# A change to a kernel

A Trainium2 kernel in Tile for eight cores. Each change is traced through the code before it is run; then its result is given, and at the end why.

## The inputs

From the reference program:

~~~python
D_MODEL = 1024
BATCH = 1
SEQ = 1024
DEPTH = 1
CONV_WIDTH = D_MODEL // 2
CONV_K = 3
N_HEADS = 4
HEAD_DIM = D_MODEL // 16
V_DIM = 2 * HEAD_DIM
ATTN_WIDTH = N_HEADS * V_DIM
N_BRANCH = 2
D_FF = 4 * D_MODEL
Q_BLOCK = 128
EPS = 1e-6
IN_WIDTH = 3 * CONV_WIDTH + 3 * ATTN_WIDTH + N_BRANCH * D_MODEL
kernel_name = "hybrid_shortconv_diffattn_alibi_encoder"
_drawn_inputs = setup_float32
def setup_float32(seed: int = 0) -> dict:
    key = jax.random.key(0)
    ks = jax.random.split(key, 12)
    f32 = jnp.float32
    n = lambda k, shp: jax.random.normal(k, shp, dtype=f32)
    return {
        "x": n(ks[0], (BATCH, SEQ, D_MODEL)),
        "w_in": n(ks[1], (DEPTH, D_MODEL, IN_WIDTH)) * D_MODEL ** -0.5,
        "b_gate": 0.01 * n(ks[2], (DEPTH, N_BRANCH, D_MODEL)),
        "conv_w": n(ks[3], (DEPTH, CONV_K, CONV_WIDTH)) * CONV_K ** -0.5,
        "w_conv_out": n(ks[4], (DEPTH, CONV_WIDTH, D_MODEL)) * CONV_WIDTH ** -0.5,
        "lambda_qk": 0.1 * n(ks[5], (DEPTH, 4, HEAD_DIM)),
        "subln_g": 1.0 + 0.02 * n(ks[6], (DEPTH, V_DIM)),
        "w_attn_out": n(ks[7], (DEPTH, ATTN_WIDTH, D_MODEL)) * ATTN_WIDTH ** -0.5,
        "w_o": n(ks[8], (DEPTH, D_MODEL, D_MODEL)) * D_MODEL ** -0.5,
        "norm_g": 1.0 + 0.02 * n(ks[9], (DEPTH, 4, D_MODEL)),
        "w_ff1": n(ks[10], (DEPTH, D_MODEL, D_FF)) * D_MODEL ** -0.5,
        "w_ff2": n(ks[11], (DEPTH, D_FF, D_MODEL)) * D_FF ** -0.5,
    }
def setup_float32(seed=0):
    import zlib
    import numpy as np
    out = dict(_drawn_inputs(seed))
    spreads = {}
    factors = {'b_gate': 8.0, 'subln_g': 5.575}
    for name, (base, spread) in spreads.items():
        noise = np.random.default_rng([zlib.crc32(name.encode()), seed]).standard_normal(out[name].shape)
        drawn = base * np.exp(spread * noise) if base else spread * noise
        out[name] = __import__('jax').numpy.asarray(drawn.astype(out[name].dtype))
    for name, factor in factors.items():
        out[name] = (out[name] * factor).astype(out[name].dtype)
    return out
def setup_inputs():
    return {k: jnp.asarray(v).astype(jnp.bfloat16) for k, v in setup_float32(0).items()}
~~~

## The kernel

This version passes the check below.

~~~python
import numpy as np
import ml_dtypes
import concourse.bass as bass
from concourse import mybir
from concourse.replica_groups import (
    CoreAddress,
    get_dma_mask_from_physical,
    logical_to_physical_core_id,
)
BF = mybir.dt.bfloat16
F32 = mybir.dt.float32
AF = mybir.ActivationFunctionType
ALU = mybir.AluOpType
AX = mybir.AxisListType
DEPTH = 4
GROUPS = [list(range(8))]
NH = 4
EPS = 1e-6
def input_shard_spec():
    return {}
def _tables():
    bf = ml_dtypes.bfloat16
    ident = np.eye(128, dtype=np.float32).astype(bf)
    qaug = np.zeros((33, 1024), np.float32)
    kaug = np.zeros((NH, 33, 1024), np.float32)
    kaug[:, 32, :] = 1.0
    dd = np.zeros((NH, 128, 128), np.float32)
    a = np.arange(128, dtype=np.float32)
    for r in range(8):
        sl = slice(r * 128, (r + 1) * 128)
        qaug[3 * r, sl] = 1.0
        qaug[3 * r + 1, sl] = 1.0
        qaug[3 * r + 2, sl] = a
    for h in range(NH):
        s = 2.0 ** (-8.0 * (h + 1) / NH)
        dd[h] = -s * np.abs(a[:, None] - a[None, :])
        for r in range(8):
            for kb in range(8):
                if r == kb:
                    continue
                sg = 1.0 if r > kb else -1.0
                sl = slice(kb * 128, (kb + 1) * 128)
                kaug[h, 3 * r, sl] = sg * s * a
                kaug[h, 3 * r + 1, sl] = sg * s * 128.0 * (kb - r)
                kaug[h, 3 * r + 2, sl] = -sg * s
    return ident, qaug.astype(bf), kaug.astype(bf), dd.astype(bf)
def kernel(tc, ins, outs):
    nc = tc.nc
    x, out = ins["x"][0], outs[0][0]
    w_in, b_gate, conv_w = ins["w_in"][0], ins["b_gate"][0], ins["conv_w"][0]
    w_co, lqk, subg = ins["w_conv_out"][0], ins["lambda_qk"][0], ins["subln_g"]
    w_ao, w_o, ng = ins["w_attn_out"][0], ins["w_o"][0], ins["norm_g"][0]
    w1, w2 = ins["w_ff1"][0], ins["w_ff2"][0]
    ident_np, qaug_np, kaug_np, dd_np = _tables()
    ident_d = nc.inline_tensor(ident_np, name="identtab")
    qaug_d = nc.inline_tensor(qaug_np, name="qaugtab")
    kaug_d = nc.inline_tensor(kaug_np.reshape(NH * 33, 1024), name="kaugtab")
    q_ = np.arange(128)
    pair_d = nc.inline_tensor((q_[:, None] % 64 == q_[None, :] % 64).astype(np.float32), name="pairtab")
    dd_d = nc.inline_tensor(dd_np.reshape(NH * 128, 128), name="ddtab")
    V, S, G, T, Y = nc.vector, nc.scalar, nc.gpsimd, nc.tensor, nc.sync
    ET = mybir.EngineType
    from contextlib import ExitStack
    with ExitStack() as st:
        cst = st.enter_context(tc.sbuf_pool(name="cst", bufs=1))
        big = st.enter_context(tc.sbuf_pool(name="big", bufs=1))
        wts = st.enter_context(tc.sbuf_pool(name="wts", bufs=1))
        act = st.enter_context(tc.sbuf_pool(name="act", bufs=1))
        wk = st.enter_context(tc.sbuf_pool(name="wk", bufs=2))
        pmm = st.enter_context(tc.psum_pool(name="pmm", bufs=5))
        ptr = st.enter_context(tc.psum_pool(name="ptr", bufs=3))
        def mmt(name="mm"):
            return pmm.tile([128, 512], F32, name=name, tag="mm")
        def trt(name="tr"):
            return ptr.tile([128, 1024], BF, name=name, tag="tr")
        def act_t(name="ac"):
            return ptr.tile([128, 512], F32, name=name, tag="tr")
        zr = act.tile([128, 4, 128], BF, name="zr")
        gr = [act.tile([128, 8, 128], BF, name=f"gr{n}") for n in range(2)]
        orv = act.tile([128, 8, 128], BF, name="orv")
        uT = [big.tile([128, 4, 8, 128], BF, name=f"uT{h}", tag=f"b{2 + h}") for h in range(2)]
        ccm = tc.collective(
            replica_groups=GROUPS, shared_outs=[zr[:], gr[0][:], gr[1][:], orv[:], uT[1][:]], sems=5)
        cc = ccm.__enter__()
        st.enter_context(tc.manual_schedule(engines={ET.PE, ET.SP, ET.Activation, ET.DVE, ET.Pool}))
        xr = big.tile([128, 4, 1024], BF, name="xr", tag="b0")
        xown = big.tile([128, 1024], BF, name="xown", tag="b1")
        uown = act.tile([128, 8, 128], BF, name="uown", tag="t4")
        def load_x(i):
            if i < 4:
                Y.dma_start(out=xr[:, i, :], in_=x[i * 128:(i + 1) * 128, :])
            else:
                Y.dma_start(out=xown[:], in_=x[bass.ds((pid & 3) * 128 + 512, 128), :])
        load_x(0)
        pid = Y.partition_id()
        head = pid // 2
        win = wts.tile([128, 8, 704], BF, name="win", tag="win")
        w_in_v = w_in.rearrange("(t p) c -> p t c", p=128)
        bases = {0: 1536, 64: 2048, 256: 512, 320: 0, 384: 1024}
        def load_w(c0):
            Y.dma_start(out=win[:, :, c0:c0 + 64], in_=w_in_v[:, :, bass.ds(pid * 64 + bases[c0], 64)])
        def load_wg(n):
            Y.dma_start(out=win[:, :, 448 + n * 128:576 + n * 128],
                        in_=w_in_v[:, :, bass.ds(pid * 128 + 3072 + n * 1024, 128)])
        g0 = cst.tile([128, 8], BF, name="g0")
        ident = cst.tile([128, 128], BF, name="ident")
        S.dma_start(out=ident[:], in_=ident_d[:, :])
        g0r = cst.tile([8, 128], BF, name="g0r")
        S.dma_start(out=g0r[:], in_=ng[0, :].rearrange("(t p) -> t p", p=128))
        load_x(4)
        load_w(0)
        load_w(64)
        load_x(1)
        load_x(2)
        load_x(3)
        Y.dma_start(out=win[:, :, 128:256], in_=w_in_v[:, :, bass.ds(head * 128 + 2560, 128)])
        kT = act.tile([128, 1024], BF, name="kT", tag="t2")
        qT = act.tile([128, 1024], BF, name="qT", tag="t1")
        Y.dma_start(out=qT[64:97, :], in_=qaug_d[:, :])
        Y.dma_start(out=kT[64:97, :], in_=kaug_d[bass.ds(head * 33, 33), :])
        ddt = cst.tile([128, 128], BF, name="ddt")
        Y.dma_start(out=ddt[:], in_=dd_d[bass.ds(head * 128, 128), :])
        load_wg(0)
        load_w(320)
        load_w(384)
        load_w(256)
        bgb = cst.tile([128, 2], BF, name="bgb")
        Y.dma_start(out=bgb[:], in_=b_gate[:, bass.ds(pid * 128, 128)].rearrange("n p -> p n"))
        cwb = cst.tile([128, 3], BF, name="cwb")
        for hf in range(2):
            Y.dma_start(out=cwb[hf * 64:(hf + 1) * 64, :],
                        in_=conv_w[:, bass.ds(pid * 64, 64)].rearrange("n p -> p n"))
        load_wg(1)
        lqb = cst.tile([128, 4, 64], BF, name="lqb")
        sgb = cst.tile([128, 1], BF, name="sgb")
        Y.dma_start(out=lqb[:].rearrange("p a b -> p (a b)"),
                    in_=lqk.flatten().unsqueeze(0).broadcast_to([128, 256]))
        Y.dma_start(out=sgb[:], in_=subg.rearrange("o p -> p o"))
        xo = act.tile([128, 1024], BF, name="xo")
        pairt = cst.tile([128, 128], F32, name="pairt")
        gb3 = cst.tile([128, 512], BF, name="gb3")
        gb = [cst.tile([128, 1024], BF, name=f"gb{gi}") for gi in (1, 2)]
        wco = wts.tile([128, 4, 1024], BF, name="wco")
        wao = wts.tile([128, 4, 1024], BF, name="wao")
        wo = wts.tile([128, 8, 1024], BF, name="wo", tag="wo")
        w1t = [wts.tile([128, 8, 512], BF, name=f"w1_{c}", tag=f"w1_{c}") for c in range(8)]
        wcov = w_co.rearrange("(r t q) c -> t r q c", t=4, q=16)
        waov = w_ao.rearrange("(t p) c -> p t c", p=128)
        wov = w_o.rearrange("(t p) c -> p t c", p=128)
        w1v = w1.rearrange("(t p) c -> p t c", p=128)
        w2v = w2.rearrange("(t p) c -> p t c", p=128)
        flight = []
        def paced(o, i):
            d = Y.dma_start(out=o, in_=i)
            if len(flight) >= DEPTH:
                tc.add_manual_dep(d.ins, flight[-DEPTH].ins.name,
                                  mybir.DependencyInfo(mybir.DependencyClass.Sync,
                                                       mybir.DependencyReason.DATA), reason="pace")
            flight.append(d)
        half = cst.tile([128, 1], F32, name="half")
        V.memset(half[:], -0.5)
        inner = act.tile([128, 514], BF, name="inner", tag="t9")
        hcs = act.tile([128, 512], BF, name="hcs")
        V.memset(hcs[:], 0.0)
        warm0 = mmt("warm0")
        for t in range(11):
            T.matmul(warm0[:], hcs[:, 0:128], hcs[:], start=True, stop=True)
        V.memset(inner[0:64, 0:1], 0.0)
        V.memset(inner[64:128, 513:514], 0.0)
        vt = act.tile([128, 8, 130], BF, name="vt", tag="t7")
        V.memset(vt[:, :, 128:130], 1.0)
        def rstd_of(ms_, n, name):
            r = wk.tile([128, n], F32, name=name, tag="rstr", bufs=4)
            t = wk.tile([128, n], F32, name=name + "t", tag="rst")
            G.tensor_scalar(t[:], ms_, EPS, None, ALU.add)
            G.tensor_tensor(r[:], t[:], half[:].broadcast_to([128, n]), ALU.pow)
            return r
        g0f = cst.tile([128, 8], F32, name="g0f")
        def fold(c0, n, ks=range(8)):
            for kt in ks:
                V.tensor_scalar(win[:, kt, c0:c0 + n], win[:, kt, c0:c0 + n], g0f[:, kt:kt + 1], None, ALU.mult)
        sqj = act.tile([128, 1024], BF, name="sqj")
        def x_tile(i):
            return xr[:, i, :] if i < 4 else xown[:]
        def x_stat(i):
            ssq = wk.tile([128, 1], F32, name="ssq", tag="ssq", bufs=4)
            S.activation(sqj[:], x_tile(i), AF.Square, scale=1.0 / 32, accum_out=ssq[:])
            return rstd_of(ssq[:], 1, "rx")
        def x_scale(i, r):
            V.tensor_scalar(x_tile(i), x_tile(i), r[:], None, ALU.mult)
        def x_tr(i):
            xt = x_tile(i)
            p = trt()
            for kt in range(8):
                T.transpose(p[:, kt * 128:(kt + 1) * 128], xt[:, kt * 128:(kt + 1) * 128], ident[:])
            dst = uT[0][:, i] if i < 4 else uown[:]
            V.tensor_copy(dst.rearrange("p k r -> p (k r)"), p[:])
        def proj_mm(p, c0, hf, ts=slice(0, 4), ks=range(8)):
            for kt in ks:
                T.matmul(p[:, ts.start * 128:ts.stop * 128].rearrange("p (j r) -> p j r", r=128),
                         win[:, kt, c0:c0 + 128], uT[hf][:, ts, kt, :], start=(kt == 0), stop=(kt == 7))
        def qk_evac(p, hf):
            sl = slice(hf * 512, (hf + 1) * 512)
            S.activation(qT[0:64, sl], p[0:64, :], AF.Copy, scale=0.125)
            V.tensor_copy(kT[0:64, sl], p[64:128, :])
        def v_mm(p, i):
            hf, t = divmod(i, 4)
            for kt in range(8):
                m = T.matmul(p[:, t * 128:(t + 1) * 128], uT[hf][:, t, kt, :],
                             win[:, kt, 128:256], start=(kt == 0), stop=(kt == 7))
            return m
        def v_evac(p, hf):
            S.activation(vt[:, hf * 4:(hf + 1) * 4, 0:128], p[:].rearrange("p (t c) -> p t c", t=4), AF.Copy)
        def conv_mm(p, c0, ks=range(8)):
            for kt in ks:
                for hf in range(2):
                    T.matmul(p[hf * 64:(hf + 1) * 64, :].rearrange("p (j r) -> p j r", r=128),
                             win[:, kt, c0:c0 + 64], uT[hf][:, :, kt, :],
                             start=(kt == 0), stop=(kt == 7))
        gT = [act.tile([128, 8, 128], BF, name=f"gT{n}") for n in range(2)]
        bgs = cst.tile([128, 2], F32, name="bgs")
        def gate_evac(p, n, hf):
            S.activation(gT[n][:, hf * 4:(hf + 1) * 4, :].rearrange("p a b -> p (a b)"), p[:],
                         AF.Tanh, scale=0.5, bias=bgs[:, n:n + 1])
        def gate_mm(p, n, hf, ks=range(8)):
            return proj_mm(p, 448 + n * 128, hf, ks=ks)
        pq = [mmt(f"pq{hf}") for hf in range(2)]
        pv_ = [mmt(f"pv{hf}") for hf in range(2)]
        rs = {}
        def fold_pool(c0, n, ks=slice(0, 8)):
            m = ks.stop - ks.start
            G.tensor_tensor(win[:, ks, c0:c0 + n], win[:, ks, c0:c0 + n],
                            g0[:, ks].unsqueeze(2).broadcast_to([128, m, n]), ALU.mult)
        def member(arm, r):
            return logical_to_physical_core_id(arm.logical - arm.logical % 8 + r, arm.node_id_4)
        order = [0, 4, 1, 2, 3]
        for i in order[:4]:
            rs[i] = x_stat(i)
        x_scale(0, rs[0])
        pg0 = trt("g0t")
        T.transpose(pg0[:, 0:8], g0r[:], ident[0:8, 0:8])
        x_scale(4, rs[4])
        x_tr(0)
        x_tr(4)
        for arm in tc.SwitchCoreId([ET.Pool], n=128):
            me = arm.logical % 8
            peers = [me // 4 * 4 + j for j in range(4)]
            total = 0
            for r in peers:
                peer = member(arm, r)
                to = CoreAddress.from_physical(peer)
                cc.remote_dma(uT[1][:, me % 4], uown[:], remote_sem=cc.sems[4], pid=to.pnc, routing_id=to.rid,
                              dma_engine_mask=get_dma_mask_from_physical(arm.pa.phys, peer))
                total += bin(get_dma_mask_from_physical(peer, arm.pa.phys)).count("1")
            cc.wait_inc(cc.sems[4], total, acquire=[uT[1][:]])
        V.tensor_copy(g0[:], pg0[:, 0:8])
        V.tensor_copy(g0f[:], g0[:])
        fold(0, 128)
        proj_mm(pq[0], 0, 0, slice(0, 1))
        x_scale(1, rs[1])
        x_tr(1)
        rs[3] = x_stat(3)
        x_scale(2, rs[2])
        proj_mm(pq[0], 0, 0, slice(1, 2))
        x_tr(2)
        fold(128, 128)
        v_mm(pv_[0], 0)
        proj_mm(pq[0], 0, 0, slice(2, 3))
        x_scale(3, rs[3])
        x_tr(3)
        v_mm(pv_[0], 1)
        v_mm(pv_[0], 2)
        proj_mm(pq[0], 0, 0, slice(3, 4))
        v_mm(pv_[0], 3)
        qk_evac(pq[0], 0)
        v_evac(pv_[0], 0)
        fold_pool(448, 128)
        V.tensor_scalar(bgs[:], bgb[:], 0.5, None, ALU.mult)
        pg = mmt("pg")
        gate_mm(pg, 0, 0)
        gate_evac(pg, 0, 0)
        proj_mm(pq[1], 0, 1)
        qk_evac(pq[1], 1)
        for i in range(4, 8):
            v_mm(pv_[1], i)
        v_evac(pv_[1], 1)
        fold_pool(320, 128)
        fold_pool(256, 64)
        fold_pool(576, 128)
        cws = cst.tile([128, 3], F32, name="cws")
        V.tensor_copy(cws[:], cwb[:])
        w2t = [None] * 8
        def load_w2(c):
            if c < 6:
                t = big.tile([128, 4, 1024], BF, name=f"w2_{c}", tag=f"b{c}")
            else:
                t = wts.tile([128, 4, 1024], BF, name=f"w2_{c}", tag=f"w1_{c - 6}")
            w2t[c] = t
            for k in range(4):
                paced(t[:, k, :], w2v[:, c * 4 + k, :])
        pT = [big.tile([128, 8, 512], BF, name=f"pT{hf}", tag=f"b{4 + hf}") for hf in range(2)]
        for gi in (1, 2):
            paced(gb[gi - 1][:], ng[gi, :].unsqueeze(0).broadcast_to([128, 1024]))
        Y.dma_start(out=pairt[:], in_=pair_d[:, :])
        for n in range(2):
            Y.dma_start(out=gb3[n * 64:(n + 1) * 64, :],
                        in_=ng[3, n * 512:(n + 1) * 512].unsqueeze(0).broadcast_to([64, 512]))
        paced(xo[:], x[bass.ds(pid * 128, 128), :])
        for t in range(4):
            paced(wco[:, t, :], wcov[t])
        for t in range(4):
            paced(wao[:, t, :], waov[:, t, :])
        for t in range(8):
            paced(wo[:, t, :], wov[:, t, :])
        for c in range(8):
            for k in range(4):
                paced(w1t[c][:, 2 * k:2 * k + 2, :], w1v[:, 2 * k:2 * k + 2, c * 512:(c + 1) * 512])
        load_w2(0)
        load_w2(1)
        mx = act.tile([128, 8, 2], F32, name="mx")
        mneg = act.tile([128, 8], BF, name="mneg")
        def s1(qb):
            for kh in range(2):
                p = mmt("s1")
                inb = (qb // 4 == kh)
                mm = T.matmul(p[:], qT[0:88, qb * 128:(qb + 1) * 128], kT[0:88, kh * 512:(kh + 1) * 512],
                              start=True, stop=not inb)
                if inb:
                    c = (qb % 4) * 128
                    mm = T.matmul(p[:, c:c + 128], ident[:], ddt[:], start=False, stop=True)
                V.reduce_max(mx[:, qb, kh:kh + 1], p[:], axis=AX.X)
            return mm
        def mrow(hf):
            sl = slice(hf * 4, hf * 4 + 4)
            V.tensor_reduce(mneg[:, sl], mx[:, sl, :], AX.X, ALU.max, negate=True)
            p = mmt("mr")
            for t in range(4):
                qb = hf * 4 + t
                T.matmul(p[:, t * 128:(t + 1) * 128], mneg[:, qb:qb + 1].broadcast_to([128, 128]),
                         ident[:], start=True, stop=True)
            S.activation(qT[96:97, hf * 512:hf * 512 + 256], p[96:97, 0:256], AF.Copy)
            V.tensor_copy(qT[96:97, hf * 512 + 256:(hf + 1) * 512], p[96:97, 256:512])
        def s2(hf, kbs):
            for kb in kbs:
                p = mmt("s2")
                inb = (kb // 4 == hf)
                mm = T.matmul(p[:], kT[0:97, kb * 128:(kb + 1) * 128], qT[0:97, hf * 512:(hf + 1) * 512],
                              start=True, stop=not inb)
                if inb:
                    c = (kb % 4) * 128
                    mm = T.matmul(p[:, c:c + 128], ident[:], ddt[:], start=False, stop=True)
                S.activation(pT[hf][:, kb, :], p[:], AF.Exp)
            return mm
        osend = act.tile([128, 8, 128], BF, name="osend")
        def pv(qb):
            hf, t = divmod(qb, 4)
            po = act_t("po")
            for kb in range(8):
                mm = T.matmul(po[:, 0:130], pT[hf][:, kb, t * 128:(t + 1) * 128], vt[:, kb, :],
                              start=(kb == 0), stop=(kb == 7))
            rl = wk.tile([128, 1], F32, name="rl", tag="rl")
            V.reciprocal(rl[:], po[:, 128:129])
            V.tensor_scalar(osend[:, qb, :], po[:, 0:128], rl[:], None, ALU.mult)
            return mm
        g12 = act.tile([128, 1024], BF, name="g12", tag="t6")
        xg2 = act.tile([128, 1024], BF, name="xg2")
        G.tensor_scalar(gb[0][:], gb[0][:], 0.5, None, ALU.mult)
        G.tensor_tensor(g12[:], gb[0][:], gb[1][:], ALU.mult)
        G.tensor_tensor(xg2[:], xo[:], gb[1][:], ALU.mult)
        s1(0)
        s1(1)
        ph = mmt("ph")
        conv_mm(ph, 320, range(0, 4))
        s1(2)
        conv_mm(ph, 320, range(4, 8))
        S.activation(hcs[:], ph[:], AF.Copy)
        s1(3)
        ph = mmt("ph")
        conv_mm(ph, 384, range(0, 4))
        s1(4)
        conv_mm(ph, 384, range(4, 8))
        mrow(0)
        s1(5)
        V.tensor_tensor(inner[:, 1:513], hcs[:], ph[:], ALU.mult)
        V.tensor_copy(inner[0:64, 513:514], inner[64:128, 1:2])
        V.tensor_copy(inner[64:128, 0:1], inner[0:64, 512:513])
        s2(0, range(0, 2))
        pb = mmt("pb")
        conv_mm(pb, 256, range(0, 4))
        s1(6)
        s2(0, range(2, 4))
        conv_mm(pb, 256, range(4, 8))
        bcs = act.tile([128, 512], BF, name="bcs", tag="t3")
        S.activation(bcs[:], pb[:], AF.Copy)
        s1(7)
        s2(0, range(4, 8))
        mrow(1)
        cv = [act.tile([128, 512], F32, name=f"cv{i}", tag=f"hb{i}") for i in range(2)]
        zT = act.tile([64, 8, 128], BF, name="zT", tag="t8")
        G.tensor_scalar(cv[0][:], inner[:, 0:512], cws[:, 0:1], None, ALU.mult)
        for t in range(1, 3):
            G.tensor_scalar(cv[1][:], inner[:, t:t + 512], cws[:, t:t + 1], None, ALU.mult)
            G.tensor_tensor(cv[0][:], cv[0][:], cv[1][:], ALU.add)
        for hf in range(2):
            sl = slice(hf * 64, (hf + 1) * 64)
            G.tensor_tensor(zT[:, hf * 4:(hf + 1) * 4, :].rearrange("p a b -> p (a b)"), cv[0][sl, :], bcs[sl, :],
                            ALU.mult)
        inc = cc.remote_dma_broadcast_einops(zr[:], zT[:].rearrange("p s f -> p (s f)"),
                                             remote_sem=cc.sems[0],
                                             rearrange="R (t q) (S f) -> S (R q) t f", sizes={"t": 4, "q": 16})
        cc.wait_inc(cc.sems[0], inc, acquire=[zr[:]])
        pv(0)
        pv(1)
        s2(1, range(0, 2))
        pv(2)
        s2(1, range(2, 4))
        pv(3)
        sgs = cst.tile([128, 1], F32, name="sgs")
        V.tensor_scalar(sgs[:], sgb[:], 0.8, None, ALU.mult)
        lp = cst.tile([128, 2, 64], F32, name="lp")
        V.tensor_tensor(lp[:], lqb[:, 0::2, :], lqb[:, 1::2, :], ALU.mult)
        ls = cst.tile([128, 2], F32, name="ls")
        V.reduce_sum(ls[:], lp[:], axis=AX.X)
        le = cst.tile([128, 2], F32, name="le")
        S.activation(le[:], ls[:], AF.Exp)
        neglam = cst.tile([128, 1], F32, name="neglam")
        V.scalar_tensor_tensor(neglam[:], le[:, 1:2], -0.2, le[:, 0:1], ALU.add, ALU.subtract)
        s2(1, range(4, 6))
        s2(1, range(6, 8))
        pg = mmt("pg")
        gate_mm(pg, 0, 1)
        gate_evac(pg, 0, 1)
        inc = cc.remote_dma_broadcast_einops(gr[0][:], gT[0][:], remote_sem=cc.sems[1],
                                             rearrange="R p S f -> S p R f")
        cc.wait_inc(cc.sems[1], inc, acquire=[gr[0][:]])
        for qb in range(4, 8):
            pv(qb)
        inc = cc.remote_dma_broadcast_einops(orv[:], osend[:], remote_sem=cc.sems[3],
                                             rearrange="R p S f -> S p R f")
        cc.wait_inc(cc.sems[3], inc, acquire=[orv[:]])
        for hf in range(2):
            pg = mmt("pg")
            gate_mm(pg, 1, hf)
            gate_evac(pg, 1, hf)
        pyc = [mmt(f"yc{hh}") for hh in range(2)]
        def y_conv(hh):
            for c4 in range(4):
                c = hh * 4 + c4
                for t in range(4):
                    T.matmul(pyc[hh][:, c4 * 128:(c4 + 1) * 128], wco[:, t, c * 128:(c + 1) * 128], zr[:, t, :],
                             start=(t == 0), stop=(t == 3))
        y_conv(0)
        for c in range(2, 6):
            load_w2(c)
        ovw = orv[:].rearrange("p (h j) f -> p h j f", j=2)
        oc = act.tile([128, 4, 128], BF, name="oc")
        V.scalar_tensor_tensor(oc[:], ovw[:, :, 1, :], neglam[:], ovw[:, :, 0, :], ALU.mult, ALU.add)
        osq = act.tile([128, 4, 128], BF, name="osq")
        oss = act.tile([128, 4], F32, name="oss")
        for h in range(4):
            V.scalar_tensor_tensor(osq[:, h, :], oc[:, h, :], 1.0 / 128, oc[:, h, :], ALU.mult, ALU.mult,
                                   accum_out=oss[:, h:h + 1])
        orr = rstd_of(oss[:], 4, "orr")
        inc = cc.remote_dma_broadcast_einops(gr[1][:], gT[1][:], remote_sem=cc.sems[2],
                                             rearrange="R p S f -> S p R f")
        cc.wait_inc(cc.sems[2], inc, acquire=[gr[1][:]])
        ccm.__exit__(None, None, None)
        y_conv(1)
        pt = trt("ot")
        for h in range(4):
            V.tensor_scalar(oc[:, h, :], oc[:, h, :], orr[:, h:h + 1], None, ALU.mult)
            T.transpose(pt[:, h * 128:(h + 1) * 128], oc[:, h, :], ident[:])
        oT = act.tile([128, 4, 128], BF, name="oT")
        V.tensor_scalar(oT[:].rearrange("p a b -> p (a b)"), pt[:, 0:512], sgs[:], None, ALU.mult)
        mg0 = act.tile([128, 8, 128], BF, name="mg0", tag="t8")
        for hh in range(2):
            V.scalar_tensor_tensor(mg0[:, hh * 4:(hh + 1) * 4, :], gr[0][:, hh * 4:(hh + 1) * 4, :], 1.0,
                                   pyc[hh][:].rearrange("p (c f) -> p c f", c=4), ALU.add, ALU.mult)
        mg1 = act.tile([128, 8, 128], BF, name="mg1", tag="t1")
        mg = act.tile([128, 8, 128], BF, name="mg", tag="t2")
        for hh in range(2):
            p = mmt("ya")
            for c4 in range(4):
                c = hh * 4 + c4
                for t in range(4):
                    T.matmul(p[:, c4 * 128:(c4 + 1) * 128], wao[:, t, c * 128:(c + 1) * 128], oT[:, t, :],
                             start=(t == 0), stop=(t == 3))
            sl = slice(hh * 4, (hh + 1) * 4)
            V.scalar_tensor_tensor(mg1[:, sl, :], gr[1][:, sl, :], 1.0,
                                   p[:].rearrange("p (c f) -> p c f", c=4), ALU.add, ALU.mult)
            V.tensor_tensor(mg[:, sl, :], mg0[:, sl, :], mg1[:, sl, :], ALU.add)
        cols = [(0, 512), (512, 384), (896, 128)]
        mp = [act_t("mp0"), act_t("mp1"), mmt("mp2")]
        for t in range(4):
            for n in (0, 1):
                a, w = cols[n]
                T.matmul(mp[n][:, 0:w], mg[:, t, :], wo[:, t, a:a + w], start=(t == 0), stop=False)
        for n in range(3):
            a, w = cols[n]
            for t in range(4 if n < 2 else 0, 8):
                T.matmul(mp[n][:, 0:w], mg[:, t, :], wo[:, t, a:a + w], start=(t == 0), stop=(t == 7))
        hp = [mmt("hp0"), mmt("hp1")]
        for n in range(2):
            for c in range(4):
                T.matmul(hp[n][:, c * 128:(c + 1) * 128], xg2[:, (n * 4 + c) * 128:(n * 4 + c + 1) * 128], ident[:],
                         start=(c == 0), stop=False)
        warm = mmt("warm")
        for t in range(5):
            T.matmul(warm[:], ident[:], wo[:, t, 0:512], start=True, stop=True)
        ms = act.tile([128, 4], F32, name="ms")
        V.memset(ms[:, 3:4], EPS)
        msum = act.tile([128, 1], F32, name="msum")
        m12 = act.tile([128, 1024], BF, name="m12", tag="t3")
        for n in range(3):
            a, w = cols[n]
            S.activation(sqj[:, 0:w], mp[n][:, 0:w], AF.Square, scale=0.5 / 32, accum_out=ms[:, n:n + 1])
            if n == 2:
                V.reduce_sum(msum[:], ms[:], axis=AX.X)
            V.tensor_tensor(m12[:, a:a + w], mp[n][:, 0:w], g12[:, a:a + w], ALU.mult)
        mr = act.tile([128, 1], F32, name="mr")
        G.tensor_tensor(mr[:], msum[:], half[:], ALU.pow)
        hb = [act.tile([128, 512], F32, name=f"hb{g}", tag=f"hb{g}") for g in range(2)]
        hss = act.tile([128, 2], F32, name="hss")
        hT = act.tile([128, 8, 128], BF, name="hT", tag="t4")
        dg = act.tile([128, 128], BF, name="dg")
        V.tensor_scalar(dg[:], ident[:], mr[:], None, ALU.mult)
        for n in range(2):
            for c in range(4):
                T.matmul(hp[n][:, c * 128:(c + 1) * 128], m12[:, (n * 4 + c) * 128:(n * 4 + c + 1) * 128], dg[:],
                         start=False, stop=(c == 3))
        S.activation(hT[:, 4:8, :].rearrange("p a b -> p (a b)"), hp[1][:], AF.Copy)
        V.tensor_copy(hT[:, 0:4, :].rearrange("p a b -> p (a b)"), hp[0][:])
        for g in range(2):
            for n in range(3):
                a, w = cols[n]
                i, b = (0, a) if n == 0 else (1, a - 512)
                dst = hb[g][i * 64:(i + 1) * 64, b:b + w]
                src = slice(g * 64, (g + 1) * 64)
                V.scalar_tensor_tensor(dst, mp[n][src, 0:w], mr[src, :], gb[0][src, a:a + w], ALU.mult, ALU.mult)
                V.tensor_tensor(dst, dst, xo[src, a:a + w], ALU.add)
            S.activation(sqj[:, 0:512], hb[g][:], AF.Square, accum_out=hss[:, g:g + 1])
        aT = wts.tile([128, 32, 128], BF, name="aT", tag="win")
        for c in range(8):
            p = mmt("f1")
            for f in range(4):
                for kt in range(8):
                    T.matmul(p[:, f * 128:(f + 1) * 128], w1t[c][:, kt, f * 128:(f + 1) * 128], hT[:, kt, :],
                             start=(kt == 0), stop=(kt == 7))
            if c == 4:
                ph = act_t("hs")
                T.matmul(ph[:, 0:2], pairt[:], hss[:], start=True, stop=True)
                msh = act.tile([128, 2], F32, name="msh")
                V.tensor_scalar(msh[:], ph[:, 0:2], 1.0 / 1024, EPS, ALU.mult, ALU.add)
                em = act.tile([128, 2], F32, name="em")
                V.scalar_tensor_tensor(em[:], msh[:], EPS, msh[:], ALU.mult, ALU.mult)
            rl_ = wk.tile([128, 512], BF, name="relu", tag="relu")
            S.activation(rl_[:], p[:], AF.Relu)
            V.tensor_tensor(aT[:, c * 4:(c + 1) * 4, :].rearrange("p a b -> p (a b)"), rl_[:], rl_[:], ALU.mult)
        load_w2(6)
        load_w2(7)
        oall = wts.tile([128, 2, 8, 512], BF, name="oall", tag="wo")
        ob = act.tile([128, 2, 512], BF, name="ob", tag="t6")
        fs = act.tile([128, 2], F32, name="fs")
        ccm = tc.collective(replica_groups=GROUPS, shared_outs=[oall[:]], sems=2)
        cc = ccm.__enter__()
        outv = out.rearrange("(r g q) (n c) -> g n q r c", g=2, q=64, n=2)
        def ff2(fp, g, ts):
            for t in ts:
                for n in range(2):
                    T.matmul(fp[n * 64:(n + 1) * 64, :], aT[:, t, g * 64:(g + 1) * 64],
                             w2t[t // 4][:, t % 4, n * 512:(n + 1) * 512], start=(t == 0), stop=(t == 31))
        fps = [mmt(f"fp{g}") for g in range(2)]
        ff2(fps[0], 0, range(16))
        ff2(fps[1], 1, range(16))
        ff2(fps[0], 0, range(16, 32))
        ff2(fps[1], 1, range(16, 22))
        for g in range(2):
            fp = fps[g]
            S.activation(sqj[:, 0:512], fp[:], AF.Square, accum_out=fs[:, g:g + 1])
            fg = act.tile([128, 512], F32, name=f"fg{g}", tag=f"t{1 + g}")
            V.tensor_tensor(fg[:], fp[:], gb3[:], ALU.mult)
            pf = act_t("fst")
            T.matmul(pf[:, 0:1], pairt[:], fs[:, g:g + 1], start=True, stop=True)
            if g == 0:
                ff2(fps[1], 1, range(22, 32))
            fr0 = act.tile([128, 1], F32, name=f"fr0{g}")
            V.tensor_scalar(fr0[:], pf[:, 0:1], 1.0 / 1024, em[:, g:g + 1], ALU.mult, ALU.add)
            fr = act.tile([128, 1], F32, name=f"fr{g}")
            G.tensor_tensor(fr[:], fr0[:], half[:], ALU.pow)
            V.scalar_tensor_tensor(ob[:, g, :], fg[:], fr[:], hb[g][:], ALU.mult, ALU.add)
            for arm in tc.SwitchCoreId([ET.Pool], n=128):
                me = arm.logical % 8
                if me:
                    peer = logical_to_physical_core_id(arm.logical - me, arm.node_id_4)
                    to = CoreAddress.from_physical(peer)
                    mask = get_dma_mask_from_physical(arm.pa.phys, peer)
                    cc.remote_dma(oall[:, g, me, :], ob[:, g, :], remote_sem=cc.sems[g],
                                  pid=to.pnc, routing_id=to.rid, dma_engine_mask=mask)
                else:
                    cc.wait_entry_barrier(synchronizes=[oall[:, g]])
                    total = 0
                    for r in range(1, 8):
                        src = logical_to_physical_core_id(arm.logical + r, arm.node_id_4)
                        total += bin(get_dma_mask_from_physical(src, arm.pa.phys)).count("1")
                    cc.wait_inc(cc.sems[g], total, acquire=[oall[:, g]])
            with tc.If(pid == 0):
                for n in range(2):
                    Y.dma_start(out=outv[g, n, :, 0, :], in_=ob[n * 64:(n + 1) * 64, g, :])
                for n in range(2):
                    Y.dma_start(out=outv[g, n, :, 1:8, :], in_=oall[n * 64:(n + 1) * 64, g, 1:8, :])
        ccm.__exit__(None, None, None)
~~~

## The check

Each version is built for the chip and then run in the instruction-level simulator with its race detector on. The run must end, and the outputs must be finite and agree with the reference within bounds. A version can fail by a data race, a semaphore race, a deadlock, NaN or inf, wrong values, a read of memory that it has not written, or a refusal by the build. The simulator fills memory that was never written with NaN and refuses most reads of bytes that still belong to an earlier tile. Tile gives a tile its slot at its first write; tiles of one tag take their slots in the order in which the code first writes them, while other ready work may be reordered; a deadlock over slots is found when the kernel is built. The race detector takes semaphore waits and drains, with what follows from them, as order. Queue order serves between TensorE's matmuls and transposes, except in the row-tile case below; on another engine it does not order a compute instruction's write after an earlier compute instruction's read, whatever the distance. It also counts as data races, when nothing orders them, two engines on one PSUM bank and 32-partition quadrant, reads included; two matmuls from different row tiles of one tiling mode into one bank and quadrant; and two Pool instructions in which different Q7 cores both read or both write the same 16 partitions, the cores being counted from each operand's start partition. A wait on an engine's compute instruction covers its earlier compute instructions. Most reads of SBUF or PSUM bytes last written under another tensor's name are refused, padding included.

## Change 1, to the kernel above

~~~diff
--- before.py
+++ after.py
@@ -97,20 +97,20 @@
         win = wts.tile([128, 8, 704], BF, name="win", tag="win")
         w_in_v = w_in.rearrange("(t p) c -> p t c", p=128)
         bases = {0: 1536, 64: 2048, 256: 512, 320: 0, 384: 1024}
-        def load_w(c0):
-            Y.dma_start(out=win[:, :, c0:c0 + 64], in_=w_in_v[:, :, bass.ds(pid * 64 + bases[c0], 64)])
-        def load_wg(n):
-            Y.dma_start(out=win[:, :, 448 + n * 128:576 + n * 128],
-                        in_=w_in_v[:, :, bass.ds(pid * 128 + 3072 + n * 1024, 128)])
+        def load_w(c0, dma=Y.dma_start):
+            dma(out=win[:, :, c0:c0 + 64], in_=w_in_v[:, :, bass.ds(pid * 64 + bases[c0], 64)])
+        def load_wg(n, dma=Y.dma_start):
+            dma(out=win[:, :, 448 + n * 128:576 + n * 128],
+                in_=w_in_v[:, :, bass.ds(pid * 128 + 3072 + n * 1024, 128)])
         g0 = cst.tile([128, 8], BF, name="g0")
         ident = cst.tile([128, 128], BF, name="ident")
         S.dma_start(out=ident[:], in_=ident_d[:, :])
         g0r = cst.tile([8, 128], BF, name="g0r")
         S.dma_start(out=g0r[:], in_=ng[0, :].rearrange("(t p) -> t p", p=128))
         load_x(4)
+        load_x(1)
         load_w(0)
         load_w(64)
-        load_x(1)
         load_x(2)
         load_x(3)
         Y.dma_start(out=win[:, :, 128:256], in_=w_in_v[:, :, bass.ds(head * 128 + 2560, 128)])
@@ -120,22 +120,10 @@
         Y.dma_start(out=kT[64:97, :], in_=kaug_d[bass.ds(head * 33, 33), :])
         ddt = cst.tile([128, 128], BF, name="ddt")
         Y.dma_start(out=ddt[:], in_=dd_d[bass.ds(head * 128, 128), :])
-        load_wg(0)
-        load_w(320)
-        load_w(384)
-        load_w(256)
         bgb = cst.tile([128, 2], BF, name="bgb")
-        Y.dma_start(out=bgb[:], in_=b_gate[:, bass.ds(pid * 128, 128)].rearrange("n p -> p n"))
         cwb = cst.tile([128, 3], BF, name="cwb")
-        for hf in range(2):
-            Y.dma_start(out=cwb[hf * 64:(hf + 1) * 64, :],
-                        in_=conv_w[:, bass.ds(pid * 64, 64)].rearrange("n p -> p n"))
-        load_wg(1)
         lqb = cst.tile([128, 4, 64], BF, name="lqb")
         sgb = cst.tile([128, 1], BF, name="sgb")
-        Y.dma_start(out=lqb[:].rearrange("p a b -> p (a b)"),
-                    in_=lqk.flatten().unsqueeze(0).broadcast_to([128, 256]))
-        Y.dma_start(out=sgb[:], in_=subg.rearrange("o p -> p o"))
         xo = act.tile([128, 1024], BF, name="xo")
         pairt = cst.tile([128, 128], F32, name="pairt")
         gb3 = cst.tile([128, 512], BF, name="gb3")
@@ -150,8 +138,8 @@
         w1v = w1.rearrange("(t p) c -> p t c", p=128)
         w2v = w2.rearrange("(t p) c -> p t c", p=128)
         flight = []
-        def paced(o, i):
-            d = Y.dma_start(out=o, in_=i)
+        def paced(out, in_):
+            d = Y.dma_start(out=out, in_=in_)
             if len(flight) >= DEPTH:
                 tc.add_manual_dep(d.ins, flight[-DEPTH].ins.name,
                                   mybir.DependencyInfo(mybir.DependencyClass.Sync,
@@ -193,8 +181,12 @@
             p = trt()
             for kt in range(8):
                 T.transpose(p[:, kt * 128:(kt + 1) * 128], xt[:, kt * 128:(kt + 1) * 128], ident[:])
-            dst = uT[0][:, i] if i < 4 else uown[:]
-            V.tensor_copy(dst.rearrange("p k r -> p (k r)"), p[:])
+            return p
+        def x_evac(i, p):
+            dst = (uT[0][:, i] if i < 4 else uown[:]).rearrange("p k r -> p (k r)")
+            if i in (2, 3):
+                return S.activation(dst, p[:], AF.Copy)
+            return V.tensor_copy(dst, p[:])
         def proj_mm(p, c0, hf, ts=slice(0, 4), ks=range(8)):
             for kt in ks:
                 T.matmul(p[:, ts.start * 128:ts.stop * 128].rearrange("p (j r) -> p j r", r=128),
@@ -233,15 +225,22 @@
                             g0[:, ks].unsqueeze(2).broadcast_to([128, m, n]), ALU.mult)
         def member(arm, r):
             return logical_to_physical_core_id(arm.logical - arm.logical % 8 + r, arm.node_id_4)
-        order = [0, 4, 1, 2, 3]
-        for i in order[:4]:
+        tr = {}
+        for i in (0, 4, 1):
             rs[i] = x_stat(i)
-        x_scale(0, rs[0])
         pg0 = trt("g0t")
         T.transpose(pg0[:, 0:8], g0r[:], ident[0:8, 0:8])
+        V.tensor_copy(g0[:], pg0[:, 0:8])
+        V.tensor_copy(g0f[:], g0[:])
+        x_scale(0, rs[0])
+        tr[0] = x_tr(0)
+        x_evac(0, tr[0])
         x_scale(4, rs[4])
-        x_tr(0)
-        x_tr(4)
+        tr[4] = x_tr(4)
+        fold_pool(0, 64)
+        x_scale(1, rs[1])
+        sent = x_evac(4, tr[4])
+        tr[1] = x_tr(1)
         for arm in tc.SwitchCoreId([ET.Pool], n=128):
             me = arm.logical % 8
             peers = [me // 4 * 4 + j for j in range(4)]
@@ -253,40 +252,50 @@
                               dma_engine_mask=get_dma_mask_from_physical(arm.pa.phys, peer))
                 total += bin(get_dma_mask_from_physical(peer, arm.pa.phys)).count("1")
             cc.wait_inc(cc.sems[4], total, acquire=[uT[1][:]])
-        V.tensor_copy(g0[:], pg0[:, 0:8])
-        V.tensor_copy(g0f[:], g0[:])
-        fold(0, 128)
+        fold(64, 64)
+        x_evac(1, tr[1])
+        for i in (2, 3):
+            rs[i] = x_stat(i)
+        fold_pool(128, 128, slice(4, 8))
         proj_mm(pq[0], 0, 0, slice(0, 1))
-        x_scale(1, rs[1])
-        x_tr(1)
-        rs[3] = x_stat(3)
         x_scale(2, rs[2])
+        tr[2] = x_tr(2)
+        x_evac(2, tr[2])
         proj_mm(pq[0], 0, 0, slice(1, 2))
-        x_tr(2)
-        fold(128, 128)
+        x_scale(3, rs[3])
+        tr[3] = x_tr(3)
+        x_evac(3, tr[3])
+        fold(128, 128, range(4))
         v_mm(pv_[0], 0)
         proj_mm(pq[0], 0, 0, slice(2, 3))
-        x_scale(3, rs[3])
-        x_tr(3)
         v_mm(pv_[0], 1)
+        proj_mm(pq[0], 0, 0, slice(3, 4))
         v_mm(pv_[0], 2)
-        proj_mm(pq[0], 0, 0, slice(3, 4))
+        qk_evac(pq[0], 0)
         v_mm(pv_[0], 3)
-        qk_evac(pq[0], 0)
         v_evac(pv_[0], 0)
-        fold_pool(448, 128)
-        V.tensor_scalar(bgs[:], bgb[:], 0.5, None, ALU.mult)
-        pg = mmt("pg")
-        gate_mm(pg, 0, 0)
-        gate_evac(pg, 0, 0)
         proj_mm(pq[1], 0, 1)
         qk_evac(pq[1], 1)
         for i in range(4, 8):
             v_mm(pv_[1], i)
         v_evac(pv_[1], 1)
+        flight.extend([sent] * DEPTH)
+        for c0 in (320, 384, 256):
+            load_w(c0, paced)
+        load_wg(0, paced)
+        Y.dma_start(out=bgb[:], in_=b_gate[:, bass.ds(pid * 128, 128)].rearrange("n p -> p n"))
+        for hf in range(2):
+            Y.dma_start(out=cwb[hf * 64:(hf + 1) * 64, :],
+                        in_=conv_w[:, bass.ds(pid * 64, 64)].rearrange("n p -> p n"))
+        load_wg(1, paced)
+        Y.dma_start(out=lqb[:].rearrange("p a b -> p (a b)"),
+                    in_=lqk.flatten().unsqueeze(0).broadcast_to([128, 256]))
+        Y.dma_start(out=sgb[:], in_=subg.rearrange("o p -> p o"))
         fold_pool(320, 128)
         fold_pool(256, 64)
+        fold_pool(448, 128)
         fold_pool(576, 128)
+        V.tensor_scalar(bgs[:], bgb[:], 0.5, None, ALU.mult)
         cws = cst.tile([128, 3], F32, name="cws")
         V.tensor_copy(cws[:], cwb[:])
         w2t = [None] * 8
@@ -394,6 +403,9 @@
         S.activation(bcs[:], pb[:], AF.Copy)
         s1(7)
         s2(0, range(4, 8))
+        pg = mmt("pg")
+        gate_mm(pg, 0, 0)
+        gate_evac(pg, 0, 0)
         mrow(1)
         cv = [act.tile([128, 512], F32, name=f"cv{i}", tag=f"hb{i}") for i in range(2)]
         zT = act.tile([64, 8, 128], BF, name="zT", tag="t8")
~~~

### Trace

1. Hunks in order.
 - `load_w`/`load_wg` take a `dma` argument that defaults to `Y.dma_start`; `load_x(1)` moves ahead of `load_w(0)`.
 - The loads of win 256:704, bgb, cwb, lqb and sgb leave the head of the SP queue.
 - `paced(o, i)` becomes `paced(out, in_)`.
 - `x_tr` returns its PSUM tile; the new `x_evac` copies it out, on ScalarE for tiles 2 and 3 and on VectorE for the others.
 - The start sequence is reordered: stats 0, 4, 1, then g0, tiles 0, 4, 1, the send, then stats 2, 3. Folds are split between Pool and DVE.
 - `flight` is seeded with `sent` four times; the removed loads return after `v_evac(pv_[1], 1)`.
 - The `pg` gate product for half 0 moves behind `s2(0, range(4, 8))`.

2. Names and calls. `load_w(320, paced)` calls `dma(out=..., in_=...)`, which matches `paced(out, in_)`. Older calls such as `paced(gb[gi - 1][:], ...)` are positional and still fit. The parameter `out` hides the kernel's `out` only inside `paced`, whose body does not need the outer one. The removed `order` list has no printed user left: the old loop over `order[:4]` went with it.

3. Does every moved load still come before its first reader? win 320:448, 256:320 and 448:576 are loaded, then bgb, cwb, win 576:704, lqb and sgb. After them come `fold_pool(320, 128)`, `(256, 64)`, `(448, 128)`, `(576, 128)`, then `bgs` from bgb and `cws` from cwb. lqb is read at `lp` and sgb at `sgs`, far later. Before the loads, `proj_mm(p, 0, ...)` reads only columns 0:128 and `v_mm` 128:256. The moved `gate_mm(pg, 0, 0)` was the one early reader of 448:576, and it now stands after the fold. So no column is read unwritten.

4. Folding exactly once. Columns 0:64 are scaled by `fold_pool(0, 64)` and 64:128 by `fold(64, 64)`. Columns 128:256 have kt 4..7 from `fold_pool(128, 128, slice(4, 8))`, with m = 4 and g0[:, 4:8] broadcast to [128, 4, 128], and kt 0..3 from `fold(128, 128, range(4))`. Columns 256:320, 320:448, 448:576 and 576:704 each get one Pool fold. That sums to 704 columns over eight kt without overlap. g0 is written by `V.tensor_copy(g0[:], pg0[:, 0:8])` before the first of these. The operands are SBUF only, so Pool may take them, and every operand starts at partition 0, so each Q7 core keeps its own sixteen.

5. Tag "tr", three slots. First writes run g0t, tr0, tr4, tr1, tr2, tr3.
 - g0t, tr0 and tr4 take slots 0, 1, 2.
 - tr1 needs g0t released: its reader is the g0 copy, first in this DVE stretch.
 - tr2 needs tr0 released: `x_evac(0, tr[0])`, ahead on DVE.
 - tr3 needs tr4 released: `sent = x_evac(4, tr[4])`, ahead as well.
 Could DVE stop before `x_evac(4)` on something that needs tr1? Between stand `x_scale(4)` and `x_scale(1)`, which need the stats of 4 and 1 and their loads. None of those needs tr1, so no cycle forms. The later po tiles follow released ones.

6. Work tags. `rstr` has four slots; rx is made for 0, 4, 1, 2, 3. The fifth waits for `x_scale(0, rs[0])`, which DVE issues long before. `ssq` has four; the fifth Square waits for Pool's add on tile 0, also early. `rst` has two slots and is used on Pool alone, in order.

7. Does Pool hang? Its order is rstd 0, 4, 1, `fold_pool(0, 64)`, the switch, rstd 2, 3, `fold_pool(128, ...)`. The switch sends `uown` and waits with `cc.wait_inc(cc.sems[4], total, ...)`. Tiles 2 and 3 on every core now stand behind that wait. A peer's send needs its own `uown`, hence xown, rs[4], tr4 and `x_evac(4)`, plus Pool's earlier work: win 0:64, g0, stats 0, 4, 1. None of these needs stats 2 or 3 or data from another core. All cores can send before any wait must end. The increments and the total are untouched, so sems[4] keeps its meaning.

8. SP pacing. The first four paced DMAs depend on flight[-4] = `sent`; load_wg(1) depends on load_w(320), gb 1 on load_w(384), and so on, each an earlier instruction. SP waiting for `sent` could hang only if `sent` needed an SP load queued behind; it needs x tiles 0, 4, 1, all at the head of the queue. Pool's `fold_pool(0, 64)` needs load_w(0), also at the head. `sent` comes from `return V.tensor_copy(dst, p[:])`, since 4 is not in (2, 3), so it is an instruction rather than None. That an engine instruction carries `.ins` as a DMA does is not visible in the printed lines; `.ins` is used only on `d` from `Y.dma_start`.

9. Tiles 2 and 3 on ScalarE. `S.activation(dst, p[:], AF.Copy)` reads 2 KiB of bf16 in one bank into SBUF; the Trainium skill's PSUM page allows ScalarE reads of any dtype at element alignment. Do two engines meet on that bank? The bank of tr2 is tr0's old one, whose DVE reader must end before tr2's write. During the copy PE writes tr3 or pq/pv, other banks. ACT order is stat 2, stat 3, evac 2, evac 3: evac 2 needs `x_scale(2)`, which needs rs[2] only. DVE's `x_scale(3)` needs rs[3], whose Square is ahead on ACT. No loop. DVE's `fold(128, 128, range(4))` comes after `x_scale(3)` and needs nothing from ACT's copies.

10. Accumulation in pq[0] and pv[0]. Each slice group of eight kt runs through before the next start in that bank: proj slices 0, 1, 2, 3 and v 0..3 alternate between two different banks. A start clears bits of the bank, not data, and finished slices are not added to again. `qk_evac(pq[0], 0)` stands after slice 3; ACT takes partitions 0:64 and DVE 64:128, separate quadrants. `v_mm(pv_[0], 3)` behind it writes another bank.

11. "mm" with five slots: warm0, pq0, pv0, pq1, pv1, then s1 pairs. The first s1 tile takes warm0's slot, the next pq0's, already evacuated. The moved pg comes after four s2 tiles, each with an Exp ahead on ACT; its Tanh is ahead of mrow(1)'s ACT copy. PE, ACT and DVE meet these tiles in one common order. uT[0] is still live: its tag b2 goes to `load_w2(2)`, printed after `y_conv(0)`, and gT[0] is complete after `gate_evac(pg, 0, 1)`, ahead of its broadcast.

12. In-place writes. `x_scale(i)` overwrites an x tile that ACT's Square read; the scale takes r from Pool, which took ssq from that Square, so the write is ordered by data. The late DMAs into win hit columns nobody has touched. xr and xown go to w2 tiles through the unchanged `load_w2(0)` and `load_w2(1)`, after the last transposes in code order.

13. Weighing: names, slots, semaphores, banks and fold coverage all close. The riskiest new access is the late load of win 448:576 followed by its fold and gate, closed by `fold_pool(448, 128)` standing after `load_wg(0, paced)` and before `gate_mm(pg, 0, 0)`. The one open point is `.ins` on the DVE copy, which would be a build matter. The forecast is a pass.

Verdict before the run: it passes the check (chance of passing: 83 in 100).

### Result

The version passed the check.

## Why change 1 passed

A near version read memory that it had not written, or went out of bounds:

~~~text
concourse.bass_interp.WorkerFailure: Worker process crashed during simulation: 1 (exit code 1), 2 (exit code 1), 3 (exit code 1), 5 (exit code 1), 7 (exit code 1), 8 (exit code 1)
Worker 1 raised RuntimeError: Attempt to read data for sbuf tensor win_132 (id: 15) accessed memory that's uninitialized
(The other workers' errors are in this exception's `raised`, and on stderr.)
~~~

From that version to this one:

~~~diff
--- before.py
+++ after.py
@@ -280,4 +280,16 @@
             v_mm(pv_[1], i)
         v_evac(pv_[1], 1)
+        flight.extend([sent] * DEPTH)
+        for c0 in (320, 384, 256):
+            load_w(c0, paced)
+        load_wg(0, paced)
+        Y.dma_start(out=bgb[:], in_=b_gate[:, bass.ds(pid * 128, 128)].rearrange("n p -> p n"))
+        for hf in range(2):
+            Y.dma_start(out=cwb[hf * 64:(hf + 1) * 64, :],
+                        in_=conv_w[:, bass.ds(pid * 64, 64)].rearrange("n p -> p n"))
+        load_wg(1, paced)
+        Y.dma_start(out=lqb[:].rearrange("p a b -> p (a b)"),
+                    in_=lqk.flatten().unsqueeze(0).broadcast_to([128, 256]))
+        Y.dma_start(out=sgb[:], in_=subg.rearrange("o p -> p o"))
         fold_pool(320, 128)
         fold_pool(256, 64)
@@ -297,16 +309,4 @@
                 paced(t[:, k, :], w2v[:, c * 4 + k, :])
         pT = [big.tile([128, 8, 512], BF, name=f"pT{hf}", tag=f"b{4 + hf}") for hf in range(2)]
-        flight.extend([sent] * DEPTH)
-        for c0 in (320, 384, 256):
-            load_w(c0, paced)
-        load_wg(0, paced)
-        Y.dma_start(out=bgb[:], in_=b_gate[:, bass.ds(pid * 128, 128)].rearrange("n p -> p n"))
-        for hf in range(2):
-            Y.dma_start(out=cwb[hf * 64:(hf + 1) * 64, :],
-                        in_=conv_w[:, bass.ds(pid * 64, 64)].rearrange("n p -> p n"))
-        load_wg(1, paced)
-        Y.dma_start(out=lqb[:].rearrange("p a b -> p (a b)"),
-                    in_=lqk.flatten().unsqueeze(0).broadcast_to([128, 256]))
-        Y.dma_start(out=sgb[:], in_=subg.rearrange("o p -> p o"))
         for gi in (1, 2):
             paced(gb[gi - 1][:], ng[gi, :].unsqueeze(0).broadcast_to([128, 1024]))
~~~

The change takes the loads of `win` columns 256:704, and of `bgb` and `cwb`, off the head of the SP queue, so each must be issued again before its first reader in code order. The passing version does this: after `v_evac(pv_[1], 1)` come the loop `for c0 in (320, 384, 256):` with `load_w(c0, paced)`, then `load_wg(0, paced)` and `load_wg(1, paced)`, and only afterwards `fold_pool(320, 128)`, `(256, 64)`, `(448, 128)` and `(576, 128)`. Those four folds cover exactly 256:704.

The near version differs only in where that block stands: after the `pT` line, below the folds. Its run stopped on uninitialized `win_132`. The folds read and rewrite `win` in place, so the first read without a writer is likely `fold_pool(320, 128)`; the message names the tensor, not the instruction. `bgs` and `cws` would likewise have read `bgb` and `cwb` too early, which no message shows.

The deciding rule comes from the code and the stated check: Tile tracks dependencies in the order the code writes accesses, so a load written later cannot feed an earlier read, however the queues run.

On a chip. No chip run of this version is shown, and a pass in the simulator leaves that open.

The trace in hindsight. The forecast was right, and step 3 decided it by placing loads before folds.

Step 7, "Tiles 2 and 3 on every core now stand behind that wait", is false: `cc.wait_inc` only declares a count and by default holds no engine. This core's later accesses to `uT[1]`, named in `acquire=`, wait, and the statistics of tiles 2 and 3 are not among them, so Pool goes on to these. The hang question closes sooner than the step thought.

Step 3, "was the one early reader of 448:576", is false: `fold_pool(448, 128)` read those columns before it, and moved too.

Step 8 left `.ins` on the `V.tensor_copy` result open; the passing build settles it.

To carry over. When loads are moved later in a Tile kernel, list every reader of each column range, in-place scalings included, and check that the load is written above the first of them.
